# A change to a kernel

A Trainium2 kernel in raw Bass. Each change is traced through the code before it is run; then its result is given, and at the end why.

## The inputs

From the reference program:

~~~python
D_MODEL = 1024
BATCH = 1
SEQ = 512
DEPTH = 1
MIX_WIDTH = D_MODEL
MOBA_WIDTH = MIX_WIDTH // 2
MOBA_HEAD_DIM = 64
MOBA_HEADS = MOBA_WIDTH // MOBA_HEAD_DIM
MOBA_BLOCK = 256
MOBA_TOPK = 3
QUERY_CHUNK = 128
GDN_WIDTH = MIX_WIDTH - MOBA_WIDTH
GDN_HEAD_DIM = 128
GDN_HEADS = GDN_WIDTH // GDN_HEAD_DIM
GDN_CONV = 4
GDN_CHUNK = 64
IN_SPLITS = (MOBA_WIDTH,) * 4 + (GDN_WIDTH,) * 4 + (GDN_HEADS, GDN_HEADS)
IN_WIDTH = sum(IN_SPLITS)
RMS_EPS = 1e-6
NEG_INF = -1e30
CHUNK = 64
EPS = 1e-6
LRU_WIDTH = D_MODEL
LRU_HEADS = 8
LRU_HEAD_DIM = LRU_WIDTH // LRU_HEADS
LRU_CONV = 4
LRU_C = 8.0
CONV_WIDTH = D_MODEL
CONV_GROUPS = 8
CONV_K = 3
N_BRANCHES = 2
IN_COLS = 2 * LRU_WIDTH + 3 * CONV_WIDTH + N_BRANCHES * D_MODEL
PEER_HEADS = 8
PEER_NKEYS = 128
PEER_N = PEER_NKEYS * PEER_NKEYS
PEER_DKEY = 256
PEER_HALF = PEER_DKEY // 2
PEER_TOPK = 16
PEER_BLOCK = 128
_drawn_inputs = setup_inputs
def setup_inputs(seed=0):
    out = dict(first_inputs(seed))
    for name, value in second_inputs(seed + 1).items():
        if name != "x":
            out[name + "_2"] = value
    return out
def setup_inputs(seed=0):
    import zlib
    import numpy as np
    out = dict(_drawn_inputs(seed))
    spreads = {}
    factors = {'norm1_g_2': 2.831,
     'conv_a_b_2': 15.427,
     'b_a_2': 64.0,
     'b_x_2': 64.0,
     'norm2_g_2': 26.392,
     'final_g_2': 8.077}
    for name, (base, spread) in spreads.items():
        noise = np.random.default_rng([zlib.crc32(name.encode()), seed]).standard_normal(out[name].shape)
        drawn = base * np.exp(spread * noise) if base else spread * noise
        out[name] = __import__('jax').numpy.asarray(drawn.astype(out[name].dtype))
    for name, factor in factors.items():
        out[name] = (out[name] * factor).astype(out[name].dtype)
    return out
~~~

## The kernel

This version passes the check below. Parts that the changes do not touch are left out, as marked.

~~~python
from contextlib import ExitStack
from itertools import groupby
import concourse.bass as bass
from concourse import mybir
F32 = mybir.dt.float32
F32R = mybir.dt.float32r
BF16 = mybir.dt.bfloat16
U32 = mybir.dt.uint32
ALU = mybir.AluOpType
ACT = mybir.ActivationFunctionType
AX_X = mybir.AxisListType.X
P = 128
T = 512
TT = T // P
D = 1024
# ... lines 16 to 25 left out
G_CONV = 4
# ... lines 27 to 30 left out
PEER_HEADS, NKEYS, TOPK = 8, 128, 16
EXPERT_TILES = NKEYS
# ... lines 33 to 39 stand in the diff
                  ("conv_a_b", 8), ("b_a", 8), ("b_x", 8), ("conv_b", 24), ("lam", 8)):
    COLS[_name] = (_at, _n)
# ... lines 42 to 44 left out
class Chain:
    def __init__(self, eng, sem, i=None, per=0, done=0):
        self.eng, self.sem, self.i, self.per, self.n, self.done = eng, sem, i, per, 0, done
    def value(self):
        return self.done + self.n if self.i is None else self.i * self.per + (self.done + self.n)
    def add(self, ins):
        self.n += 1
        ins.then_inc(self.sem, 1)
    def wait(self):
        self.eng.wait_ge(self.sem, self.value())
    def __call__(self, ins):
        self.add(ins)
        self.wait()
    def end(self):
        assert self.i is None or self.n == self.per, (self.n, self.per)
def after(count):
    return count + 1
class Kit:
    def __init__(self, nc, ctx):
        self.nc, self.ctx, self.used, self.over = nc, ctx, [], []
    def sb(self, name, shape, dt=F32, ctx=None, side=None):
        return (ctx or self.ctx).enter_context(self.nc.sbuf_tensor(name, shape, dt, side=side))
    def sem(self, name):
        self.used.append(self.nc.alloc_semaphore(name=name))
        return self.used[-1]
    def credit(self):
        engines = (self.nc.sync, self.nc.scalar, self.nc.vector, self.nc.tensor)
        for n, sem in enumerate(self.used):
# ... lines 73 to 76 left out
        for _, group in groupby(enumerate(self.over), lambda at: at[1].num - at[0]):
            nums = [sem.num for _, sem in group]
            self.nc.gpsimd.sem_clear(range(nums[0], nums[-1] + 1))
        for sem in self.over:
# ... lines 81 to 94 left out
    def __init__(self, nc, k, tag, out, weight, xs, stat, rooted=False):
        self.k, self.out, self.w0, self.xs, self.stat, self.rooted = k, out, COLS[weight][0], xs, stat, rooted
        self.vec, self.sq, self.root, self.scaled, self.turned, self.his, self.los = (
            k.sem(f"{tag}_{n}") for n in ("vec", "sq", "root", "scaled", "turned", "hi", "lo"))
# ... lines 99 to 138 left out
def project_first(nc, k, io, src, w8, proj, gates, z_raw):
# ... lines 140 to 144 left out
    step = per * sections
    steps = Z_FROM // step
    pairs, unit_pairs = n_ch // 2, G_HEADS
    with ExitStack() as st:
# ... lines 149 to 173 left out
        rows = [k.sb(f"rows{n}", [P, P], ctx=st) for n in range(2)]
# ... lines 175 to 179 left out
        rows_in, other_rows_in, w8_in, ident_zero, ident_done, row_made, values_set, rows_turned, cols_done = (
# ... lines 181 to 191 left out
        late = proj[:, Q0:Q0 + DC, :].rearrange("p (t a) n -> p t (a n)", t=TT)
        norm = NormAndTurn(nc, k, "p_norm", src, "norm_pre", [late[:, t, :] for t in range(TT)], stat)
        with nc.Block() as block:
            @block.sync
            def _(sp):
                def load(i, b):
                    sp.dma_start(raw[b][:, :, :], w_dram[:, :, bass.ds(chunk(i) * P + b * SEC, SEC)]).then_inc(raw_in[b], 16)
# ... lines 199 to 236 left out
            def _(pe):
# ... lines 238 to 267 left out
                def body(i, convolved, square, scaled):
# ... lines 269 to 293 left out
            def _(act):
# ... lines 295 to 325 left out
                def body(i, convolved, square, scaled):
# ... lines 327 to 455 left out
        steps = [(p, b, qt) for p in range(2) for qt in range(TT) for b in range(2)]
# ... lines 457 to 615 left out
def delta_prepare(nc, k, qkv, gates, kept):
    beta, g = gates
    H = G_HEADS
    heads = lambda ap: ap.rearrange("p (h n) -> p h n", h=H)
    with ExitStack() as st:
        two = lambda name: [k.sb(f"d_{name}{a}", [P, H, P], ctx=st) for a in range(2)]
        qst, kst, vst, dec, at, m, mt, x, tmp = (two(n) for n in ("q", "k", "v", "dec", "at", "m", "mt", "x", "tmp"))
# ... lines 623 to 789 left out
def scan_gate_project(nc, k, io, gates, kept, qkv, mixed, z_proj, xt, x_raw, last_raw, stat_next, next_loads):
    hi, lo = xt
    beta, _ = gates
    H, half = G_HEADS, A_HEADS * A_DH
    o = mixed[:, :, half:D]
    heads = lambda ap: ap.rearrange("p (h n) -> p h n", h=H)
    order = (4, 5, 0, 1, 2, 3)
    with ExitStack() as st:
        late_w = [[k.sb(f"o1_{n}{c}", [P, D], F32R, ctx=st) for n in ("whi", "wlo")] for c in range(2, DC)]
        S = k.sb("s_S", [P, H, P], ctx=st)
# ... lines 800 to 829 left out
        with nc.Block() as block:
# ... lines 831 to 979 left out
                        dve.tensor_scalar(v, v, stat[:, 2, t * H + h:t * H + h + 1], None, ALU.mult).then_inc(s["scaled"], 1)
# ... lines 981 to 1036 left out
            def _(act):
# ... lines 1038 to 1100 left out
                for t in range(TT):
                    for n in range(2 * t, 2 * t + 2):
# ... lines 1103 to 1105 left out
                        act.activation(junk[n % 2], k.ps[n][:, :], ACT.Square,
                                       accum_out=halves[:, t, n % 2:n % 2 + 1]).then_inc(half_squared, 1)
# ... lines 1108 to 1176 left out
def mixers(nc, k, io, src, out, raw, split_to, out_raw):
# ... lines 1178 to 1181 left out
    with ExitStack() as st:
# ... lines 1183 to 1185 left out
        xc, r, ig, tau, den, e, a, mult, h, ge, vb, cv, yb, sa, sb_ = (work[:, n, :] for n in range(15))
# ... lines 1187 to 1193 left out
        VEC = 17
        w_out_in = k.sem("x_w_out_in")
        k.credit()
        norm = NormAndTurn(nc, k, "x_norm", src, "norm1",
                           [work[:, 2 * t:2 * t + 2, :].rearrange("p a n -> p (a n)") for t in range(TT)], k.norm_stat, rooted=True)
        with nc.Block() as block:
            @block.sync
            def _(sp):
                def load(i, first):
                    for n in range(7):
                        if not first:
                            sp.wait_ge(w_lo[n], after(i))
                            sp.dma_start(raw[n][:, :, :], w_dram[:, :, bass.ds(i * P + W_COLUMNS[n] * D, P)]).then_inc(raw_in[n], 16)
                        if n == XA:
                            if not first:
                                sp.wait_ge(s["i_ready"], after(i))
                            for j, name in enumerate(("w_a_2", "w_x_2")):
                                sp.dma_start(w_gate[:, j, :], io[name][0, bass.ds(i, 1), :, :].rearrange("a i j -> (a i) j")
                                             ).then_inc(s["gate_in"], 16)
# ... lines 1213 to 1219 left out
            def _(dve):
# ... lines 1221 to 1255 left out
                def head(i, more):
                    chain = Chain(dve, s["vec"], i, VEC, done=1)
# ... lines 1258 to 1380 left out
def choose_experts(nc, k, io, src, raw, chosen, rows, residual, acts, early_out):
    H, K, LOW = PEER_HEADS, TOPK, -3.0e38
# ... lines 1383 to 1385 left out
    steps = 4
    per = GROUPS // steps
    heads = H // steps
# ... lines 1389 to 1391 left out
    with ExitStack() as st:
# ... lines 1393 to 1397 left out
        rest = k.sb("k_rest", [P, TT * per, NKEYS], ctx=st)
# ... lines 1399 to 1414 left out
        sel = k.sb("k_sel", [P, 3, steps, pairs, K], ctx=st)
# ... lines 1416 to 1420 left out
        act_of = lambda e: u_act[e % 4][:, 0:DENSE] if e < EARLY - 2 else k.xh[:, 1, (e - EARLY + 2) * DENSE + P:(e - EARLY + 3) * DENSE + P]
        u_in, u_next_in = k.sems("k_u_in", 2), k.sem("k_u_next_in")
        u_turned, u_copied, u_low, u_product, u_made = (
            k.sem(f"k_{n}") for n in ("u_turned", "u_copied", "u_low", "u_product", "u_made"))
# ... lines 1425 to 1428 left out
        s = {n: k.sem(f"k_{n}") for n in names}
        def kept_order(i):
            return (2, 3, 0, 1) if i == steps - 1 else range(TT)
        def low(eng, sec):
            b = sec % 4
# ... lines 1434 to 1441 stand in the diff
        with nc.Block() as block:
            @block.sync
            def _(sp):
                for sec in range(sections):
# ... lines 1446 to 1448 left out
                    if sec == 1:
# ... lines 1450 to 1455 stand in the diff
                    if e >= 2:
                        sp.wait_ge(u_turned, after(e - 1))
                    sp.dma_start(u_raw[e % 2], u_dram[:, e, :]).then_inc(u_in[e % 2], 16)
# ... lines 1459 to 1461 left out
                for e in range(EARLY):
                    sp.wait_ge(u_made, after(e + 1))
                    sp.dma_start(acts[e], act_of(e)).then_inc(early_out[e % 4], 16)
# ... lines 1465 to 1474 left out
            def _(pe):
# ... lines 1476 to 1529 left out
                for e in range(EARLY):
                    pe.wait_ge(u_low, after(e + 1))
                    if e == EARLY - 1:
                        turn_chosen()
                    if e >= 2:
                        pe.wait_ge(u_made, after(e - 1))
                    else:
# ... lines 1537 to 1543 stand in the diff
            @block.scalar
            def _(act):
                def high(sec):
# ... lines 1547 to 1551 left out
                    act.activation(whi[b][:, :, :], raw[sec % 2][:, :, :], ACT.Copy).then_inc(w_hi[b], 1)
# ... lines 1553 to 1592 left out
                for e in range(EARLY):
# ... lines 1594 to 1597 left out
                    if e == EARLY - 1:
                        for t in range(LAST):
                            act.wait_ge(s["turned"], after(t + 1))
                            act.activation(chosen[:, :, t * P:(t + 1) * P], k.ps[2 + t][:, 0:3 * P].rearrange("p (n t) -> p n t", n=3), ACT.Copy)
                    act.wait_ge(u_product, after(e + 1))
                    if e >= 4:
# ... lines 1604 to 1612 stand in the diff
                    pool.wait_ge(u_copied, after(4 * (e + 1)))
                    pool.tensor_tensor(u_lo[e % 4], u_turn[e % 2], u_hi[e % 4].bitcast(F32), ALU.subtract).then_inc(u_low, 1)
# ... lines 1615 to 1620 stand in the diff
                low(dve, 1)
                dve.wait_ge(gain_in, after(16))
                dve.wait_ge(norm.scaled, TT)
                dve.tensor_tensor(rows["x"][:, :], xs[LAST], gain[:, :], ALU.mult).then_inc(row_made, 1)
                dve.wait_ge(row_made, after(1))
                for sec in range(2, 4):
                    low(dve, sec)
                for i in range(steps):
# ... lines 1629 to 1631 left out
                    for n, t in enumerate(kept_order(i)):
                        dve.wait_ge(s["sc_kept"], after(4 * (i + 1) + n + 1))
# ... lines 1634 to 1639 stand in the diff
                    order.wait()
                    dve.sem_inc(s["read"], 1)
                    for g in range(TT * per):
                        order.add(dve.max(top[:, g, 8:16], rest[:, g, :]))
# ... lines 1644 to 1671 left out
                    dve.tensor_tensor(best[:, i, :, :], best[:, i, :, :], largest[:, i, :].unsqueeze(2).to_broadcast([P, pairs, K]),
                                      ALU.subtract).then_inc(s["shifted"], 1)
# ... lines 1674 to 1677 left out
                    order(dve.scalar_tensor_tensor(out=last, in0=q, scalar=float(MID // 8), in1=r, op0=ALU.is_equal, op1=ALU.mult))
                    order.add(dve.tensor_tensor(rank[:, 0, :, :], rank[:, 0, :, :], last, ALU.add))
                    order(dve.tensor_tensor(r, r, last, ALU.subtract))
                    order(dve.tensor_tensor(rank[:, 1, :, :], rank[:, 1, :, :], r, ALU.add))
                    if i:
# ... lines 1683 to 1688 stand in the diff
                                                           in1=top_f[b][:, :, c].unsqueeze(2).to_broadcast([P, 2 * pairs, K]),
                                                           op0=ALU.is_equal, op1=ALU.mult))
                    order.wait()
                    dve.tensor_reduce(sel[:, 0:2, i, :, :].rearrange("p s m a -> p s (m a)"), all_picked, AX_X, ALU.add
# ... lines 1693 to 1702 left out
                dve.scalar_tensor_tensor(out=by_step(rows["index"][:, :]), in0=of_last(0), scalar=float(NKEYS), in1=of_last(1),
                                         op0=ALU.mult, op1=ALU.add).then_inc(rows_done, 1)
                dve.tensor_copy(by_step(rows["weight"][:, :]), of_last(2)).then_inc(rows_done, 1)
                for t in range(LAST):
                    for n in range(3):
                        ins = dve.tensor_copy(flat[:, (t * 3 + n) * P:(t * 3 + n + 1) * P].rearrange("p (i r) -> p i r", i=steps),
                                              sel[:, n, :, heads * t:heads * (t + 1), :].rearrange("p i h a -> p i (h a)"))
                        if t == LAST - 1 and n == 2:
                            order.wait()
# ... lines 1712 to 1717 stand in the diff
CHUNK_STEPS = CHUNK // TOK_TILE
# ... lines 1719 to 1727 stand in the diff
    v_dram = io["peer_v_2"][0].rearrange("(p c) d -> p c d", c=NKEYS)
    away = DENSE - P
    u_dram = io["peer_u_2"][0].rearrange("(p c) d -> p c d", c=NKEYS)
# ... lines 1731 to 1738 stand in the diff
        two = [k.sb(f"u_two{b}", [P, TOK_TILE, 2, P], F32R, ctx=st) for b in range(2)]
        match = k.sb("u_match", [P, TOK_TILE, P], ctx=st)
        weight_hi = k.sb("u_weight_hi", [P, DENSE], F32R, ctx=st)
        weight_lo = k.sb("u_weight_lo", [P, DENSE], ctx=st)
        uhi = [k.sb(f"u_hi{s}", [P, DC, P], F32R, ctx=st) for s in range(2)]
# ... lines 1744 to 1751 stand in the diff
            for c in range(CHUNKS):
                chunk(c)
                with eng.Fori(c * chunk_rounds, (c + 1) * chunk_rounds) as n:
                    body(n, c)
            if late_rounds:
                for n in range(spread_rounds, rounds):
                    late_rounds(n)
            else:
                with eng.Fori(spread_rounds, rounds - 1) as n:
                    body(n, None)
                body(rounds - 1, None)
        def ahead(n, u, by=1):
# ... lines 1764 to 1774 stand in the diff
        last_ga = [match[:, :, :].rearrange("p q n -> p (q n)")[:, 0:DENSE], weight_lo[:, :]]
        vhi, vlo = ([x[b][:, :, :].rearrange("p c n -> p (c n)") for b in range(2)] for x in (uhi, ulo))
        hhi = [one[b][:, :, :].rearrange("p q n -> p (q n)")[:, 0:DENSE] for b in range(2)]
        hlo = [two[b][:, :, :, :].rearrange("p q h n -> p (q h n)")[:, 0:DENSE] for b in range(2)]
        rest, gain = k.sb("v_residual", [P, TT, D], ctx=st), rows["slots"][PER]
        warm = k.sb("v_warm", [P, 1], ctx=st)
        v_in, ga_in, gg_in = (k.sems(f"v_{n}", PER) for n in ("in", "ga_in", "gg_in"))
        slot_v, slot_h = k.sems("v_split_slot", PER), k.sems("v_weighted_slot", PER)
        v = {n: k.sems(f"v_{n}", 2) for n in ("vhi_done", "hhi_done", "hlo_done", "used")}
        acted, weighed, summed = (k.sem(f"v_{n}") for n in ("acted", "weighed", "summed"))
# ... lines 1785 to 1790 left out
        row_in, piece_out = k.sems("u_row_in", SLOTS), k.sems("u_piece_out", 2)
        gain_in, res_in, closed, added, squared, rooted, vec, done, stored = (
            k.sem(f"v_{n}") for n in ("gain_in", "res_in", "closed", "added", "squared", "rooted", "vec", "done", "stored"))
# ... lines 1794 to 1796 left out
        inverted, scaled_last, last_done = (k.sem(f"v_{n}") for n in ("inverted", "scaled_last", "last_done"))
        total_of = rows["x"]
        with nc.Block() as block:
            @block.sync
            def _(sp):
                def load(n, u):
                    b, before = place(n, u)
                    sp.wait_ge(s["turned"][b], after(before * 2))
                    sp.dma_start(raw[b], u_dram[:, bass.ds((n * PER + (u + EARLY)) % EXPERT_TILES, 1), :].rearrange("p a d -> p (a d)")
                                 ).then_inc(s["raw_in"][b], 16)
                def load_v(n, u):
# ... lines 1808 to 1832 stand in the diff
                        sp.wait_ge(s["turned"][u - 2], after(2 * uses))
                    load_v(0, u)
                for u in range(PER):
                    sp.wait_ge(slot_v[u], after(1))
                    load_v(1, u)
                    if u == 0:
                        for b in range(2):
# ... lines 1840 to 1846 stand in the diff
                        sp.wait_ge(slot_v[u], after(n))
# ... lines 1848 to 1850 left out
                sp.wait_ge(done, 1)
                sp.dma_start(out_t[0], y[:, 0, :]).then_inc(stored, 16)
                sp.wait_ge(last_done, 1)
                sp.dma_start(out_t[LAST], y[:, LAST, :]).then_inc(stored, 16)
                for t in range(1, LAST):
                    sp.wait_ge(done, t + 1)
# ... lines 1857 to 1859 left out
            def _(pool):
                u_rows = io["peer_u_2"][0]
# ... lines 1862 to 1904 stand in the diff
                for n in range(P):
                    fetch_v(n)
                pool.wait_ge(gain_in, 16)
                pool.wait_ge(scaled_last, 1)
                pool.tensor_tensor(y[:, LAST, :], y[:, LAST, :], gain[:, :], ALU.mult).then_inc(last_done, 1)
            @block.tensor
            def _(pe):
# ... lines 1912 to 1919 left out
                def spread_tokens(step, b):
                    pe.wait_ge(one_done, after(step + 1))
                    pe.wait_ge(two_done, after(step * 2 + 2))
                    pe.wait_ge(spread_kept, after(step))
# ... lines 1924 to 1926 left out
                    mm.then_inc(spread_ready, 1)
                def multiply(n, u):
                    b, before = place(n, u)
                    pe.wait_ge(s["ga_done"][b], after(before))
                    for c in range(DC):
# ... lines 1932 to 1938 stand in the diff
                    for u in range(PER):
# ... lines 1940 to 1977 left out
            def _(dve):
                def low(n, u):
                    b, before = place(n, u)
                    for f in range(2):
                        dve.wait_ge(s["hi_done"][b], after(before * 2 + (f + 1)))
                        dve.tensor_tensor(ulo[b][:, 4 * f:4 * f + 4, :], k.ps[2 * b + f][:, :].rearrange("p (c n) -> p c n", c=4),
                                          uhi[b][:, 4 * f:4 * f + 4, :].bitcast(F32), ALU.subtract).then_inc(s["lo_done"][b], 1)
                def onehots(at, b):
                    keys = k.row[:, :].unsqueeze(1).to_broadcast([P, TOK_TILE, P])
                    picks = lambda n: chosen[:, n, at].unsqueeze(2).to_broadcast([P, TOK_TILE, P])
                    dve.tensor_tensor(one[b][:, :, :], keys, picks(0), ALU.is_equal).then_inc(one_done, 1)
                    dve.tensor_tensor(match[:, :, :], keys, picks(1), ALU.is_equal).then_inc(match_done, 1)
                def keep(c, step):
# ... lines 1991 to 2000 stand in the diff
                        if c is not None:
                            step = n * PER + u
# ... lines 2003 to 2018 stand in the diff
                dve.memset(chosen[:, :, DENSE:DENSE + TOK_TILE], 0.0).then_inc(weight_split, 1)
# ... lines 2020 to 2027 stand in the diff
                    u, h, n = i % PER, i % 2, i // PER
                    dve.wait_ge(ga_in[u], after(n * 16 + 16))
                    dve.wait_ge(gg_in[u], after(n * 16 + 16))
                    dve.tensor_tensor(h32[h][:, 0:away], v_ga[u][:, 0:away], gg[u][:, :], ALU.mult).then_inc(slot_h[u], 1)
                    dve.tensor_tensor(h32[h][:, away:DENSE], v_ga[u][:, away:DENSE], spread[:, i, :], ALU.mult).then_inc(slot_h[u], 1)
                def weigh_next(n, u):
                    to, at = (u + 1) % PER, (n * PER + (u + 1)) % EXPERT_TILES
                    more = (u + 1) // PER
                    dve.wait_ge(ga_in[to], after((n + more) * 16 + 16))
                    dve.wait_ge(gg_in[to], after((n + more) * 16 + 16))
# ... lines 2038 to 2041 left out
                def v_tile(n, u, more):
# ... lines 2043 to 2046 left out
                        dve.tensor_tensor(vlo[b], v_raw[u], vhi[b].bitcast(F32), ALU.subtract).then_inc(slot_v[u], 1)
                        dve.wait_ge(v["hhi_done"][b], after(before + 1))
                        dve.wait_ge(slot_h[u], after(n * 2 + 2))
                        dve.tensor_tensor(hlo[b], h32[b][:, :], hhi[b].bitcast(F32), ALU.subtract).then_inc(v["hlo_done"][b], 1)
                        dve.wait_ge(v_row_in[u], n * 16 + 16)
                        if isinstance(n, int) and n == u == 0:
                            dve.wait_ge(acted, after(1))
# ... lines 2054 to 2060 stand in the diff
                for u in range(PER):
                    v_tile(0, u, True)
                with dve.Fori(1, v_rounds - 1) as n:
# ... lines 2064 to 2067 left out
                chain = Chain(dve, vec)
# ... lines 2069 to 2095 left out
            def _(act):
# ... lines 2097 to 2103 left out
                def spread_high(c, step):
                    act.wait_ge(spread_ready, after(step + 1))
                    to, parts = places(c, step)
# ... lines 2107 to 2116 left out
                def body(n, c):
                    for u in range(PER):
                        if ahead(n, u):
                            high(n, u + 1)
                        else:
                            act.wait_ge(spread_ready, after(steps))
# ... lines 2123 to 2125 left out
                        to = ga[b]
                        if not ahead(n, u, half):
# ... lines 2128 to 2135 stand in the diff
                        act.dma_start(acts[bass.ds(n * PER + (u + EARLY), 1), :, :].rearrange("a p t -> (a p) t"), to
                                      ).then_inc(s["ga_out"][b], 16)
# ... lines 2138 to 2148 stand in the diff
                with act.Fori(1, v_rounds) as n:
                    for u in range(PER):
# ... lines 2151 to 2154 left out
                for i, t in enumerate(order):
                    if i == LAST:
                        act.wait_ge(inverted, 1)
                        act.activation(y[:, LAST, :], whole(LAST), ACT.Copy, scale=stat[:, 2, 0:1]).then_inc(scaled_last, 1)
# ... lines 2159 to 2168 left out
def build(nc, io, out):
    with ExitStack() as ctx:
        k = Kit(nc, ctx)
        banks = ctx.enter_context(nc.psum_tensor("bank", [P, 8 * T], F32))
        k.ps = [banks[:, b * T:(b + 1) * T] for b in range(8)]
# ... lines 2174 to 2178 left out
        k.xh = k.sb("xh", [P, TT, D])
# ... lines 2180 to 2183 left out
            k.ones = k.sb("ones", [P, P], ctx=st)
# ... lines 2185 to 2231 left out
        residual = nc.dram_tensor("residual", (P, TT, D), F32, kind="Internal").ap()
        acts = nc.dram_tensor("acts", (EXPERT_TILES, P, DENSE), F32, kind="Internal").ap()
        weights = nc.dram_tensor("weights", (EXPERT_TILES, P, DENSE - P), F32, kind="Internal").ap()
# ... lines 2235 to 2241 stand in the diff
            k.end_stage()
# ... lines 2243 to 2249 stand in the diff
_INS = ["x", "norm_pre_w", "w_in", "conv_w", "a_log", "dt_bias", "gdn_norm_w", "w_out", "norm_post_w", "norm1_g_2",
        "w_in_2", "conv_a_w_2", "conv_a_b_2", "w_a_2", "b_a_2", "w_x_2", "b_x_2", "lru_lambda_2", "conv_b_w_2",
        "w_out_2", "norm2_g_2", "peer_wq_2", "peer_subkeys_2", "peer_u_2", "peer_v_2", "final_g_2"]
def kernel(**inputs):
# ... lines 2254 to 2258 left out
    for name in _INS:
        a = _np.ascontiguousarray(inputs[name])
        arrays[f"in_{name}_dram"] = a
        io[name] = nc.dram_tensor(f"in_{name}_dram", a.shape, mybir.dt.from_np(a.dtype), kind="ExternalInput").ap()
# ... lines 2263 to 2266 left out
~~~

## The check

Each version is built for the chip and then run in the instruction-level simulator with its race detector on. The run must end, and the outputs must be finite and agree with the reference within bounds. A version can fail by a data race, a semaphore race, a deadlock, NaN or inf, wrong values, a read of memory that it has not written, or a refusal by the build. The simulator fills memory that was never written with NaN and refuses most reads of bytes that still belong to an earlier tile. The race detector takes semaphore waits and drains, with what follows from them, as order. Queue order serves between TensorE's matmuls and transposes, except in the row-tile case below; on another engine it does not order a compute instruction's write after an earlier compute instruction's read, whatever the distance. It also counts as data races, when nothing orders them, two engines on one PSUM bank and 32-partition quadrant, reads included; two matmuls from different row tiles of one tiling mode into one bank and quadrant; and two Pool instructions in which different Q7 cores both read or both write the same 16 partitions, the cores being counted from each operand's start partition. A wait on an engine's compute instruction covers its earlier compute instructions. Most reads of SBUF or PSUM bytes last written under another tensor's name are refused, padding included.

## Change 1, to the kernel above

~~~diff
--- before.py
+++ after.py
@@ -33,7 +33,10 @@
 EARLY = 24
 DENSE = T - P
 LAST = TT - 1
-SLOTS = 5
+SLOTS = 6
+ROWED = 32
+DOTTED = DENSE - ROWED
+LANES = P // ROWED
 GROUPS = 2 * PEER_HEADS
 COLS, _at = {}, 0
 for _name, _n in (("norm_pre", 8), ("norm1", 8), ("norm2", 8), ("conv", 48), ("conv_a", 32),
@@ -1434,8 +1437,12 @@
             eng.wait_ge(w_hi[b], after(sec // 4 + 1))
             eng.tensor_tensor(wlo[b][:, :, :], raw[sec % 2][:, :, :], whi[b][:, :, :].bitcast(F32), ALU.subtract
                               ).then_inc(w_lo[b], 1)
-        gain = k.sb("k_gain", [P, D], ctx=st)
-        gain_in, row_made, rows_done = k.sem("k_gain_in"), k.sem("k_row_made"), k.sem("k_rows_done")
+        gain = rows["xa"]
+        ones = k.sb("k_ones", [P, ROWED], ctx=st)
+        gain_in, row_made, rows_done, ones_made, quarter_made, quarters_in = (
+            k.sem(f"k_{n}") for n in ("gain_in", "row_made", "rows_done", "ones_made", "quarter_made", "quarters_in"))
+        own = slice(P - ROWED, P)
+        quarter = sel[own, :, :, :, :].rearrange("p s i m a -> p (s i m a)")[:, 0:D]
         k.credit()
         xs = [a[:, 8 * n:8 * n + 8, :].rearrange("p g n -> p (g n)") for a in (sc[0], rest) for n in range(2)]
         norm = NormAndTurn(nc, k, "k_norm", src, "norm2", xs, k.norm_stat, rooted=True)
@@ -1450,6 +1457,10 @@
                         sp.dma_start(sc[1][:, :, :], keys).then_inc(s["keys_in"], 16)
                         sp.dma_start(residual, k.xh[:, :, :]).then_inc(s["residual_out"], 16)
                         sp.dma_start(gain[:, :], io["norm2_g_2"].partition_broadcast(P)).then_inc(gain_in, 16)
+                sp.wait_ge(row_made, after(1))
+                sp.wait_ge(quarter_made, after(1))
+                for lane in range(LANES):
+                    sp.dma_start(rows["xa"][lane * ROWED:(lane + 1) * ROWED, :], quarter).then_inc(quarters_in, 16)
                 def load(e):
                     if e >= EARLY:
                         return
@@ -1537,7 +1548,7 @@
                         pe.wait_ge(s["sc_kept"], after(4 * steps + 1 + e))
                     for c in range(DC):
                         for w, x in ((u_hi, hi), (u_hi, lo), (u_lo, hi)):
-                            mm = pe.matmul(k.ps[6 + e % 2][:, 0:DENSE], w[e % 4][:, c * P:(c + 1) * P], x[:, c, 0:DENSE],
+                            mm = pe.matmul(k.ps[6 + e % 2][:, 0:DOTTED], w[e % 4][:, c * P:(c + 1) * P], x[:, c, 0:DOTTED],
                                            start=(c == 0 and w is u_hi and x is hi), stop=(c == DC - 1 and w is u_lo))
                     mm.then_inc(u_product, 1)
                     turn(e + 2)
@@ -1604,9 +1615,16 @@
                         act.wait_ge(early_out[e % 4], 16 * (e // 4))
                     if e == EARLY - 2:
                         act.wait_ge(s["reduced"], after(steps))
-                    act.activation(act_of(e), k.ps[6 + e % 2][:, 0:DENSE], ACT.Gelu_apprx_tanh).then_inc(u_made, 1)
+                    if e < 4 or e >= EARLY - 2:
+                        act.wait_ge(ones_made, after(1))
+                        act.activation(act_of(e)[:, DOTTED:DENSE], ones[:, :], ACT.Copy)
+                    act.activation(act_of(e)[:, 0:DOTTED], k.ps[6 + e % 2][:, 0:DOTTED], ACT.Gelu_apprx_tanh).then_inc(u_made, 1)
             @block.gpsimd
             def _(pool):
+                pool.wait_ge(gain_in, after(16))
+                pool.wait_ge(norm.scaled, TT)
+                pool.tensor_tensor(quarter, xs[LAST - 1][own, :], gain[own, :], ALU.mult).then_inc(quarter_made, 1)
+                pool.wait_ge(quarter_made, after(1))
                 for sec in range(4, sections):
                     low(pool, sec)
                 for e in range(EARLY):
@@ -1615,6 +1633,7 @@
             @block.vector
             def _(dve):
                 order = Chain(dve, s["vec"], done=1)
+                dve.memset(ones[:, :], 1.0).then_inc(ones_made, 1)
                 norm.scale(dve)
                 low(dve, 0)
                 norm.lows(dve)
@@ -1634,6 +1653,8 @@
                         for g in range(per * t, per * (t + 1)):
                             order.add(dve.max(top[:, g, 0:8], sc[b][:, g, :]))
                     order.wait()
+                    if i == 0:
+                        dve.wait_ge(quarter_made, after(1))
                     for g in range(TT * per):
                         order.add(dve.max_index(top_i[:, g, 0:8], top[:, g, 0:8], sc[b][:, g, :]))
                         order.add(dve.match_replace(rest[:, g, :], top[:, g, 0:8], sc[b][:, g, :], LOW))
@@ -1683,6 +1704,7 @@
                         dve.wait_ge(s["reduced"], after(i))
                     else:
                         dve.wait_ge(s["residual_out"], after(16))
+                        dve.wait_ge(quarters_in, after(16 * LANES))
                     order.wait()
                     for c in range(K):
                         order.add(dve.scalar_tensor_tensor(out=picked[:, :, :, c], in0=ranks, scalar=float(c),
@@ -1712,6 +1734,12 @@
                             ins.then_inc(s["sel_done"], 1)
                         else:
                             order.add(ins)
+                for lane in range(LANES):
+                    to, of_own = slice(lane * ROWED, (lane + 1) * ROWED), lambda n: (
+                        sel[own, n, lane, heads * (LAST - 1):heads * LAST, :].rearrange("p h a -> p (h a)"))
+                    dve.scalar_tensor_tensor(out=rows["index_a"][to, :], in0=of_own(0), scalar=float(NKEYS), in1=of_own(1),
+                                             op0=ALU.mult, op1=ALU.add).then_inc(rows_done, 1)
+                    dve.tensor_copy(rows["weight_a"][to, :], of_own(2)).then_inc(rows_done, 1)
 PER = 4
 TOK_TILE = 4
 CHUNK = 64
@@ -1719,9 +1747,15 @@
 CHUNKS = DENSE // CHUNK
 STORED = CHUNKS - P // CHUNK
 PIECES = 8
+DOTS = P + ROWED
+BOTH = 16
+AT_TILE = ((0,), (1, 2), (3,), (4, 5))
+ROWED_AT = {2: 0, 5: 1}
+LAST_AT = {0: 0, 1: 1, 3: 2, 4: 3}
 def fetch_row(pool, io_rows, rows, n, slot, slot_in):
-    pool.indirect_dma_start(rows["slots"][slot][:, :], None, io_rows, bass.IndirectOffsetOnAxis(ap=rows["index"][:, n:n + 1], axis=0)
-                            ).then_inc(slot_in[slot], 16)
+    fetch_at(pool, io_rows, rows["index"][:, n:n + 1], rows["slots"][slot], slot_in[slot])
+def fetch_at(pool, io_rows, index, to, arrived):
+    pool.indirect_dma_start(to, None, io_rows, bass.IndirectOffsetOnAxis(ap=index, axis=0)).then_inc(arrived, 16)
 def expert_products(nc, k, io, src, chosen, rows, acts, early_out, weights, spread, residual, out):
     hi, lo = src
     out_t = out[0].rearrange("(t p) d -> t p d", p=P)
@@ -1731,8 +1765,9 @@
     steps = DENSE // TOK_TILE
     tiles = EXPERT_TILES - EARLY
     rounds, spread_rounds, chunk_rounds = tiles // PER, steps // PER, CHUNK_STEPS // PER
-    late_from = spread_rounds * SLOTS
+    late_from = BOTH * len(LAST_AT) + (spread_rounds - BOTH) * SLOTS
     late = (P - late_from) // (rounds - spread_rounds)
+    dots_done = spread_rounds * SLOTS
     with ExitStack() as st:
         raw = [k.xh[:, 2 + b, :] for b in range(2)]
         one = [k.sb(f"u_one{b}", [P, TOK_TILE, P], F32R, ctx=st) for b in range(2)]
@@ -1744,8 +1779,8 @@
         ulo = [k.sb(f"u_lo{s}", [P, DC, P], F32R, ctx=st) for s in range(2)]
         names = ("raw_in", "turned", "hi_done", "lo_done", "product", "ga_done", "ga_out")
         s = {n: k.sems(f"u_{n}", 2) for n in names}
-        weight_split, one_done, match_done, two_done, spread_ready, high_kept, spread_kept, dot_done = (
-            k.sem(f"u_{n}") for n in ("weight_split", "one_done", "match_done", "two_done", "spread_ready", "high_kept",
+        ones_set, rowed_ready, rowed_vec, weight_split, one_done, match_done, two_done, spread_ready, high_kept, spread_kept, dot_done = (
+            k.sem(f"u_{n}") for n in ("ones_set", "rowed_ready", "rowed_vec", "weight_split", "one_done", "match_done", "two_done", "spread_ready", "high_kept",
                                       "spread_kept", "dot_done"))
         half, uses = PER // 2, tiles // 2
         def loop(eng, body, chunk=lambda c: None, late_rounds=None):
@@ -1764,11 +1799,17 @@
             return u + by < PER or not isinstance(n, int) or n < rounds - 1
         def place(n, u):
             return u % 2, n * half + u // 2
+        def last_rank(g):
+            n, at = g // SLOTS, g % SLOTS
+            return n * len(LAST_AT) + LAST_AT[at] if n < BOTH else g - BOTH * len(ROWED_AT)
+        def last_dot(slot):
+            return max(g for g in range(DOTS) if g % SLOTS == slot) + 1
         def places(c, step):
             slots = bass.ds(step * TOK_TILE + (c % 2 * CHUNK - c * CHUNK), TOK_TILE)
             return spread[:, :, slots], k.two_banks[3].rearrange("p (q h n) -> p h n q", q=TOK_TILE, h=2)
         v_raw = [k.xh[:, u, :] for u in range(PER)]
-        v_ga = [k.sb(f"v_ga{u}", [P, DENSE], ctx=st) for u in range(PER)]
+        v_ga = [*(k.sb(f"v_ga{u}", [P, DENSE], ctx=st)[:, :] for u in range(2)),
+                *(rows["xa"][:, b * DENSE:(b + 1) * DENSE] for b in range(2))]
         gg = [k.sb(f"v_gg{u}", [P, away], ctx=st) for u in range(PER)]
         h32 = [k.sb(f"v_h{b}", [P, DENSE], ctx=st) for b in range(2)]
         ga = [k.xh[:, 1, b * T:b * T + DENSE] for b in range(2)]
@@ -1808,25 +1849,34 @@
                     sp.dma_start(v_raw[u], v_dram[:, bass.ds(n * PER + u, 1), :].rearrange("p a d -> p (a d)")).then_inc(v_in[u], 16)
                 def load_weighting(n, u):
                     at = bass.ds(n * PER + u, 1)
-                    sp.dma_start(v_ga[u][:, :], acts[at, :, :].rearrange("a p t -> (a p) t")).then_inc(ga_in[u], 16)
+                    sp.dma_start(v_ga[u], acts[at, :, :].rearrange("a p t -> (a p) t")).then_inc(ga_in[u], 16)
                     sp.dma_start(gg[u][:, :], weights[at, :, :].rearrange("a p t -> (a p) t")).then_inc(gg_in[u], 16)
-                with sp.Fori(0, spread_rounds) as n:
-                    for u in range(PER):
-                        load(n, u + 2)
-                sp.dma_start(rest[:, :, :], residual).then_inc(res_in, 16)
-                with sp.Fori(spread_rounds, rounds - 1) as n:
-                    for u in range(PER):
-                        load(n, u + 2)
-                for u in range(PER - 2):
-                    load(rounds - 1, u + 2)
+                def store(c, piece):
+                    at, slot = piece * (NKEYS // PIECES), c % 2 * CHUNK
+                    if piece == 0:
+                        sp.wait_ge(spread_kept, after(CHUNK_STEPS * (c + 1)))
+                    sp.dma_start(weights[at:at + NKEYS // PIECES, :, c * CHUNK:(c + 1) * CHUNK].rearrange("n p t -> p n t"),
+                                 spread[:, at:at + NKEYS // PIECES, slot:slot + CHUNK]).then_inc(piece_out[c % 2], 16)
+                for i in range(tiles):
+                    if i + 2 < tiles:
+                        load(i // PER, i % PER + 2)
+                    c, piece = i // CHUNK_STEPS - 1, i % CHUNK_STEPS - 2
+                    if 0 <= c < STORED and 0 <= piece < PIECES:
+                        store(c, piece)
+                    if i == steps:
+                        sp.dma_start(rest[:, :, :], residual).then_inc(res_in, 16)
                 for n in range(4):
                     sp.wait_ge(early_out[n], 16 * (EARLY // 4))
                 for c in range(2):
                     sp.wait_ge(piece_out[c], 16 * PIECES * ((STORED + 1 - c) // 2))
                 for u in range(PER):
+                    if u == 2:
+                        sp.wait_ge(dot_done, after(BOTH * SLOTS))
                     load_weighting(0, u)
                 for u in range(PER):
-                    if u == 1:
+                    if u == 0:
+                        sp.wait_ge(dot_done, after(last_dot(SLOTS - 1)))
+                    elif u == 1:
                         for b in range(2):
                             sp.wait_ge(s["ga_out"][b], after(16 * (uses - 1)))
                     elif u >= 2:
@@ -1840,7 +1890,7 @@
                             sp.wait_ge(s["ga_out"][b], after(16 * uses))
                     sp.wait_ge(slot_h[u], after(2))
                     load_weighting(1, u)
-                sp.wait_ge(dot_done, after(P))
+                sp.wait_ge(dot_done, after(DOTS))
                 sp.dma_start(gain[:, :], io["final_g_2"].partition_broadcast(P)).then_inc(gain_in, 16)
                 with sp.Fori(2, v_rounds) as n:
                     for u in range(PER):
@@ -1862,43 +1912,40 @@
                 def weigh(step):
                     b, tok = step % 2, slice(step * TOK_TILE, (step + 1) * TOK_TILE)
                     pool.wait_ge(match_done, after(step + 1))
+                    if step == DOTTED // TOK_TILE:
+                        pool.wait_ge(weight_split, after(5))
                     if step >= 2:
                         pool.wait_ge(spread_ready, after(step - 1))
                     for h, part in enumerate((weight_hi[:, tok].bitcast(F32), weight_lo[:, tok])):
                         pool.tensor_tensor(two[b][:, :, h, :], match[:, :, :], part.unsqueeze(2).to_broadcast([P, TOK_TILE, P]),
                                            ALU.mult).then_inc(two_done, 1)
-                def fetch(n):
-                    if n >= P:
+                def fetch(g):
+                    if g >= DOTS:
                         return
-                    if n >= SLOTS:
-                        pool.wait_ge(dot_done, after(n - SLOTS + 1))
-                    fetch_row(pool, u_rows, rows, n, n % SLOTS, row_in)
-                def store(c, piece):
-                    at, slot = piece * (NKEYS // PIECES), c % 2 * CHUNK
-                    if piece == 0:
-                        pool.wait_ge(spread_kept, after(CHUNK_STEPS * (c + 1)))
-                    pool.dma_start(weights[at:at + NKEYS // PIECES, :, c * CHUNK:(c + 1) * CHUNK].rearrange("n p t -> p n t"),
-                                   spread[:, at:at + NKEYS // PIECES, slot:slot + CHUNK]).then_inc(piece_out[c % 2], 16)
-                for n in range(SLOTS):
-                    fetch(n)
+                    if g >= SLOTS:
+                        pool.wait_ge(dot_done, after(g - SLOTS + 1))
+                    at = g % SLOTS
+                    if g >= BOTH * SLOTS or at in LAST_AT:
+                        fetch_row(pool, u_rows, rows, last_rank(g), at, row_in)
+                    else:
+                        n = g // SLOTS * len(ROWED_AT) + ROWED_AT[at]
+                        fetch_at(pool, u_rows, rows["index_a"][:, n:n + 1], rows["slots"][at], row_in[at])
+                for g in range(SLOTS):
+                    fetch(g)
                 pool.wait_ge(weight_split, after(3))
                 weigh(0)
                 fetched = SLOTS
                 for i in range(tiles):
                     if i + 1 < steps:
                         weigh(i + 1)
-                    c, piece = i // CHUNK_STEPS - 1, i % CHUNK_STEPS - 2
-                    if 0 <= c < STORED and 0 <= piece < PIECES:
-                        store(c, piece)
                     u = i % PER
-                    for _ in range((2 if u == PER - 1 else 1) if i < steps else (late // 2 if u % 2 == 0 else 0)):
+                    for _ in range(len(AT_TILE[u]) if i < steps else (late // 2 if u % 2 == 0 else 0)):
                         fetch(fetched)
                         fetched += 1
                 v_rows = io["peer_v_2"][0]
                 def fetch_v(n):
                     if n < PER:
-                        last_dot = max(j for j in range(P) if j % SLOTS == n)
-                        pool.wait_ge(dot_done, after(last_dot + 1))
+                        pool.wait_ge(dot_done, after(last_dot(n)))
                     else:
                         pool.wait_ge(summed, after(n - PER + 2))
                     fetch_row(pool, v_rows, rows, n, n % PER, v_row_in)
@@ -1932,7 +1979,7 @@
                         if c % 4 == 0:
                             pe.wait_ge(s["lo_done"][b], after(before * 2 + (c // 4 + 1)))
                         for w, x in ((uhi, hi), (uhi, lo), (ulo, hi)):
-                            mm = pe.matmul(k.ps[4 + b][:, 0:DENSE], w[b][:, c, :], x[:, c, 0:DENSE],
+                            mm = pe.matmul(k.ps[4 + b][:, 0:DOTTED], w[b][:, c, :], x[:, c, 0:DOTTED],
                                            start=(c == 0 and w is uhi and x is hi), stop=(c == DC - 1 and w is ulo))
                     mm.then_inc(s["product"][b], 1)
                 def body(n, c):
@@ -1991,10 +2038,29 @@
                     dve.wait_ge(high_kept, after(step + 1))
                     to, parts = places(c, step)
                     dve.tensor_tensor(to, to, parts[:, 1, :, :], ALU.add).then_inc(spread_kept, 1)
-                def dot(n, slot, count):
+                def dot(n, slot, count, x="x", to="dot"):
                     dve.wait_ge(row_in[slot], count * 16)
-                    dve.scalar_tensor_tensor(out=rows["slots"][slot][:, :], in0=rows["slots"][slot][:, :], scalar=1.0, in1=rows["x"][:, :],
-                                             op0=ALU.mult, op1=ALU.mult, accum_out=rows["dot"][:, bass.ds(n, 1)]).then_inc(dot_done, 1)
+                    dve.scalar_tensor_tensor(out=rows["slots"][slot], in0=rows["slots"][slot], scalar=1.0, in1=rows[x][:, :],
+                                             op0=ALU.mult, op1=ALU.mult, accum_out=rows[to][:, bass.ds(n, 1)]).then_inc(dot_done, 1)
+                def dots(n, c, u):
+                    for at in AT_TILE[u]:
+                        if c * chunk_rounds >= BOTH:
+                            dot(n * SLOTS + (at - BOTH * len(ROWED_AT)), at, n + 1)
+                        elif at in LAST_AT:
+                            dot(n * len(LAST_AT) + LAST_AT[at], at, n + 1)
+                        else:
+                            dot(n * len(ROWED_AT) + ROWED_AT[at], at, n + 1, "xa", "dot_a")
+                def rowed_weights(c):
+                    if c != CHUNKS - 1:
+                        return
+                    chain = Chain(dve, rowed_vec, done=1)
+                    dve.wait_ge(rowed_ready, after(1))
+                    chain(dve.tensor_tensor(rows["dot_a"][:, :], rows["dot_a"][:, :], rows["weight_a"][:, :], ALU.mult))
+                    chain(dve.transpose(chosen[:, 2, DOTTED:DENSE], rows["dot_a"][:, :]))
+                    dve.tensor_copy(weight_hi[:, DOTTED:DENSE], chosen[:, 2, DOTTED:DENSE]).then_inc(weight_split, 1)
+                    dve.wait_ge(weight_split, after(4))
+                    dve.tensor_tensor(weight_lo[:, DOTTED:DENSE], chosen[:, 2, DOTTED:DENSE], weight_hi[:, DOTTED:DENSE].bitcast(F32),
+                                      ALU.subtract).then_inc(weight_split, 1)
                 def body(n, c):
                     for u in range(PER):
                         low(n, u + 1)
@@ -2003,16 +2069,20 @@
                             dve.wait_ge(spread_ready, after(step))
                             dve.wait_ge(two_done, after(step * 2 + 2))
                             onehots(bass.ds(step * TOK_TILE + TOK_TILE, TOK_TILE), (u + 1) % 2)
-                            dot(n * SLOTS + u, u, n + 1)
+                            dots(n, c, u)
                             keep(c, step)
-                    dot(n * SLOTS + PER, PER, n + 1)
                 def late_rounds(n):
+                    if n == spread_rounds:
+                        dve.wait_ge(two_done, after(2 * steps))
+                        dve.wait_ge(match_done, after(steps + 1))
+                        for b in range(2):
+                            dve.memset(last_ga[b][:, DOTTED:DENSE], 1.0).then_inc(ones_set, 1)
                     for u in range(PER):
                         if ahead(n, u):
                             low(n, u + 1)
                         for v in range(late // 2 if u % 2 == 0 else 0):
-                            j = late_from + (n - spread_rounds) * late + u // 2 * (late // 2) + v
-                            dot(j, j % SLOTS, j // SLOTS + 1)
+                            g = dots_done + (n - spread_rounds) * late + u // 2 * (late // 2) + v
+                            dot(last_rank(g), g % SLOTS, g // SLOTS + 1)
                 dve.tensor_copy(weight_hi[:, :], chosen[:, 2, 0:DENSE]).then_inc(weight_split, 1)
                 dve.wait_ge(weight_split, after(1))
                 dve.tensor_tensor(weight_lo[:, :], chosen[:, 2, 0:DENSE], weight_hi[:, :].bitcast(F32), ALU.subtract).then_inc(weight_split, 1)
@@ -2020,8 +2090,12 @@
                 dve.wait_ge(weight_split, after(3))
                 low(0, 0)
                 onehots(slice(0, TOK_TILE), 0)
-                loop(dve, body, late_rounds=late_rounds)
-                dve.wait_ge(dot_done, after(P))
+                for n in range(2, 4):
+                    dve.wait_ge(early_out[n], 16 * (EARLY // 4))
+                for b in range(2):
+                    dve.memset(ga[b][:, DOTTED:DENSE], 1.0).then_inc(ones_set, 1)
+                loop(dve, body, rowed_weights, late_rounds)
+                dve.wait_ge(dot_done, after(DOTS))
                 dve.wait_ge(res_in, 16)
                 dve.tensor_copy(total_of[:, :], rest[:, LAST, :]).then_inc(summed, 1)
                 def weigh(i):
@@ -2054,7 +2128,7 @@
                             dve.tensor_tensor(rows["dot"][:, :], rows["dot"][:, :], rows["weight"][:, :], ALU.mult).then_inc(weighed, 1)
                             dve.wait_ge(weighed, after(1))
                         dve.wait_ge(summed, after(n * PER + (u + 1)))
-                        dve.scalar_tensor_tensor(out=total_of[:, :], in0=rows["slots"][u][:, :], scalar=rows["dot"][:, bass.ds(n * PER + u, 1)],
+                        dve.scalar_tensor_tensor(out=total_of[:, :], in0=rows["slots"][u], scalar=rows["dot"][:, bass.ds(n * PER + u, 1)],
                                                  in1=total_of[:, :], op0=ALU.mult, op1=ALU.add).then_inc(summed, 1)
                 dve.wait_ge(spread_kept, after(steps))
                 weigh(0)
@@ -2128,8 +2202,9 @@
                             to = last_ga[b]
                             act.wait_ge(match_done, after(steps + 1))
                             act.wait_ge(two_done, after(2 * steps))
+                            act.wait_ge(ones_set, after(4))
                         act.wait_ge(s["ga_out"][b], after(before * 16))
-                        act.activation(to, k.ps[4 + b][:, 0:DENSE], ACT.Gelu_apprx_tanh).then_inc(s["ga_done"][b], 1)
+                        act.activation(to[:, 0:DOTTED], k.ps[4 + b][:, 0:DOTTED], ACT.Gelu_apprx_tanh).then_inc(s["ga_done"][b], 1)
                         if c is not None:
                             spread_high(c, n * PER + u)
                         act.wait_ge(s["ga_done"][b], after(before + 1))
@@ -2138,11 +2213,13 @@
                 def chunk(c):
                     if c >= 2:
                         act.wait_ge(piece_out[c % 2], 16 * PIECES * (c // 2))
+                    if c * chunk_rounds == BOTH:
+                        act.wait_ge(dot_done, after(BOTH * SLOTS))
+                        act.activation(rows["dot_a"][:, :], rows["dot_a"][:, :], ACT.Gelu_apprx_tanh).then_inc(rowed_ready, 1)
                 high(0, 0)
-                for n in range(2, 4):
-                    act.wait_ge(early_out[n], 16 * (EARLY // 4))
+                act.wait_ge(ones_set, after(2))
                 loop(act, body, chunk)
-                act.wait_ge(dot_done, after(P))
+                act.wait_ge(dot_done, after(DOTS))
                 act.activation(rows["dot"][:, :], rows["dot"][:, :], ACT.Gelu_apprx_tanh).then_inc(acted, 1)
                 for u in range(1, PER):
                     split(0, u)
@@ -2235,7 +2312,8 @@
         with ExitStack() as st:
             chosen = k.sb("chosen", [P, 3, DENSE + TOK_TILE], ctx=st)
             rows = {"x": k.sb("row_x", [P, D], ctx=st), "index": k.sb("row_index", [P, P], U32, ctx=st),
-                    "weight": k.sb("row_weight", [P, P], ctx=st)}
+                    "weight": k.sb("row_weight", [P, P], ctx=st), "xa": k.sb("row_xa", [P, D], ctx=st),
+                    "index_a": k.sb("row_index_a", [P, ROWED], U32, ctx=st), "weight_a": k.sb("row_weight_a", [P, ROWED], ctx=st)}
             xt = (k.sb("xt3_hi", [P, DC, T], F32R, ctx=st), k.sb("xt3_lo", [P, DC, T], F32R, ctx=st))
             early_out = [nc.alloc_semaphore(name=f"early_out{n}") for n in range(4)]
             choose_experts(nc, k, io, xt, q_raw, chosen, rows, residual, acts, early_out)
@@ -2243,7 +2321,8 @@
             q_right.close()
             spread = k.sb("u_spread", [P, NKEYS, P], ctx=st)
             rows["dot"] = k.sb("row_dot", [P, P], ctx=st)
-            rows["slots"] = [k.sb(f"row_slot{n}", [P, D], ctx=st) for n in range(SLOTS)]
+            rows["dot_a"] = k.sb("row_dot_a", [P, ROWED], ctx=st)
+            rows["slots"] = [*(k.sb(f"row_slot{n}", [P, D], ctx=st)[:, :] for n in range(SLOTS - 1)), k.xh[:, 0, :]]
             expert_products(nc, k, io, xt, chosen, rows, acts, early_out, weights, spread, residual, out)
             k.end_stage()
             k.begin()
~~~

### Trace

1. Hunks in order.
- Constants: `SLOTS` 5 to 6, `ROWED` 32, `DOTTED` 352, `LANES` 4.
- choose_experts: gain moves into `rows["xa"]`; `ones`, three semaphores and `quarter` (sel, partitions 96-127) are new. SP copies quarter to four lanes of xa. The product and Gelu shrink to 352 columns, with a tail of ones. Pool makes quarter. DVE gets two waits and the `index_a`/`weight_a` writes.
- expert_products: `DOTS` = 160, `AT_TILE`, `fetch_at`; `v_ga[2:4]` lie in xa, and slot 5 is `k.xh[:, 0, :]`. Stores move from Pool to SP. New `rowed_weights`, tail memsets, ACT Gelu of `dot_a`, and `ones_set` in place of ACT's early_out waits.
- build: xa, index_a, weight_a, dot_a.

2. Numbers: steps = 384/4 = 96, tiles = 104, rounds = 26, spread_rounds = 24. late_from = 16*4 + 8*6 = 112; late = 16//2 = 8; dots_done = 144, and 144 + 16 = 160 = DOTS. Rowed rows: 16 rounds * 2 = 32. Ranks: g = 0..95 gives 0..63, g = 96 gives 64, g = 159 gives 127. In `dots`, n = 16, at = 0 gives 96 - 32 = 64, the same as `last_rank(96)`. Every column of `dot` and `dot_a` is written once.

3. xa in choose_experts. The gain DMA fills it; DVE reads it for row x (`row_made`), Pool for quarter. SP waits `row_made, after(1)` and `quarter_made, after(1)` before overwriting it. Could SP's wait stall its own producers? It stands after the sections loop, and the gain load went out at sec 1. row_made needs only norm, gain_in and low 0 and 1. Pool's quarter precedes its low(4), and needs gain_in and norm.scaled, not a later section. No cycle.

4. quarter. sel has 3*4*8*16 = 1536 elements if pairs = TT*heads = 8; the first 1024 are planes 0 and 1. Their later writer is the `tensor_reduce` into `sel[:, 0:2, i]`. At i = 0 DVE waits `quarters_in, after(16 * LANES)` = 65, the credit plus four full DMAs, so the reads are over. The source xs[2] is the first half of rest; `match_replace` overwrites rest only after `dve.wait_ge(quarter_made, after(1))`. Does Pool's 32-partition operand clash with full-width Pool work? Cores count from start partition 96, so other cores touch those partitions; the following `pool.wait_ge(quarter_made, after(1))` orders it.

5. Early tails. For e < 4, and for e = 22 and 23, ACT copies ones into columns 352-383, then Gelu increments u_made. A wait on the later ACT instruction covers the copy. u_act buffers keep their tail for e = 4..21, since later Gelus write 0:352. The matmul writes 0:352 and Gelu reads just that.

6. index_a. Lane i, row tok, column h*16+a takes `sel[96+tok, n, i, 4 + h, a]`. Both inputs start at partition 96, one quadrant, so the VectorE hang rule of the Trainium skill is not met; the output starts at 0, 32, 64 or 96. The wait that orders sel's reduce before these reads is among left-out lines ahead of the `rows["index"]` write; this read follows it.

7. Fetch and dot. Pool fetches g = 0..5, then fetch(g) waits dot_done after(g - 5), which is dot g - 6 done. At tile i it fetches len(AT_TILE[u]) rows: 6 + 144 = 150 by tile 95; the late ones reach 160. row_in[slot] is awaited at (g//6 + 1)*16, one fetch per slot per round. Could Pool's fetch at tile i block weigh and so DVE? DVE's step i runs onehots(i+1), then dots, then keep(i); weigh(i) was issued before fetch(i - 1). Nothing loops. Round-15 rows were fetched during round 14.

8. Rowed weights. ACT at chunk(4) waits dot_done after(96): dots of rounds 0-15. These need nothing of ACT's round 16; tile 64's high is issued in ACT's round 15. Gelu of dot_a increments rowed_ready. DVE at chunk 5 (step 80) waits it, multiplies and waits, transposes and waits. A 32x32 block transpose gives out[lane*32+r, tok] = in[lane*32+tok, r]; flat's layout i*32+r is what chosen holds, so tokens 352-383 match. The VectorE page gives exactly this per-block transpose.

9. Hazards there. chosen[:, 2] was read for weight_hi and weight_lo under weight_split waits after(1) and after(3), so the rewrite is ordered. onehots reads planes 0 and 1. The weight tails become weight_split 4 and 5; Pool at step 352/4 = 88 waits after(5), and earlier weigh steps read columns below 352. DVE reaches step 80 without step 88, so no cycle.

10. Tail ones in expert_products. ga sits at xh[:,1,0:384] and 512:896; acts 22 and 23 leave from 128:896. DVE waits early_out[2] and [3] at 96, memsets, and increments ones_set twice; ACT waits after(2). low(0,0) needs high(0,0), which ACT issues before that wait. last_ga tails: DVE at n = 24 waits two_done after(192) and match_done after(97), so Pool is done reading weight_lo and match; ACT waits ones_set after(4). Each DMA of 384 columns follows ga_done, hence the tail.

11. Slot 5 and xa reuse. load_v(0,0) writes xh[:,0] after `last_dot(5)` = 156, whose g = 155 is the last with g % 6 = 5. xa receives v_ga[2], v_ga[3] only after dot_done after(96), its last reader. v rows take slots 0-3 after 157..160; gain takes slot 4 after 160. Names stay xh and row_xa, so no foreign-name read.

12. Stores on SP. Chunk c is stored at tiles 16(c+1)+2 to +9, piece 0 waiting spread_kept after 16(c+1), three steps behind tiles already loaded. ACT at chunk(2) needs piece_out[0] = 128: issued by tile 25, ahead of tile 32. load's last call is i = 101, giving n = 25, u = 3. The first two loads are in left-out lines, untouched.

13. Space in expert_products, by named tensors: before, 208944 bytes (xh 16384, xt 32768, spread 65536, slots 20480, residual 16384, and the rest). Change: +4096 + 256 + 128 - 3072 = +1408, so 210352 against about 212,800. About 2,450 bytes remain for unprinted tensors such as ident, row and stat; k.row and an identity take 1024. The whole total cannot be formed. In choose_experts the change is +384.

14. Semaphores: three more in choose_experts, all made before `k.credit()` and awaited with after(); row_in stays uncredited, as `count * 16` expects. The names tuple's credit is left out, but dot_done beside the new names uses after().

15. Weighing: no unordered access, cycle or unwritten read was found. The riskiest new access is the reuse of sel's own rows as quarter, closed by `dve.wait_ge(quarters_in, after(16 * LANES))`; second is the rewrite of the weight tails, closed by `pool.wait_ge(weight_split, after(5))`. Residual risk lies in SBUF space. The forecast is a pass.

Verdict before the run: it passes the check (chance of passing: 82 in 100).

### Result

The version passed the check.

## Why change 1 passed

A near version failed with a data race:

~~~text
RaceCondition: Serialization hazard (Pool instruction with Q7 core 0 reading SBUF partitions 96-111 then Pool instruction with Q7 core 6 reading SBUF partitions 96-111): the earlier instruction is Pool instruction #165 and engine Pool is only synchronized with Pool instructions through #164 when the current instruction issues; two Q7 cores both reading, or both writing, the same 16 SBUF partitions at the same time can corrupt data and hang the Pool engine (seen on trn2 hardware). Make the Pool engine wait for the earlier instruction's completion before it issues the current one.
Earlier instruction:
[cut]
~~~

From that version to this one:

~~~diff
--- before.py
+++ after.py
@@ -1625,4 +1625,5 @@
                 pool.wait_ge(norm.scaled, TT)
                 pool.tensor_tensor(quarter, xs[LAST - 1][own, :], gain[own, :], ALU.mult).then_inc(quarter_made, 1)
+                pool.wait_ge(quarter_made, after(1))
                 for sec in range(4, sections):
                     low(pool, sec)
~~~

Pool's new instruction is the easiest place to break: `pool.tensor_tensor(quarter, xs[LAST - 1][own, :], gain[own, :], ALU.mult)`. Its operands begin at partition 96, so Q7 core 0 serves partitions 96-111. The next Pool work, `low(pool, sec)` from section 4 on, uses full-width operands, where core 6 serves 96-111.

The GPSIMD page says consecutive Pool instructions are not a barrier between Q7 cores. The check's own text counts two cores reading the same 16 partitions as a data race. What separates them is `pool.wait_ge(quarter_made, after(1))`, directly after the instruction; quarter_made rises when it completes, and `after` adds one to the count.

The near version lacked only that line. Its message names core 0, then core 6, both reading 96-111, with Pool synchronized only through #164 while the earlier instruction is #165. The message is cut, so #165 is likely the quarter product and the later one the first `low`.

The reuse of sel and rest is closed elsewhere: `dve.wait_ge(quarters_in, after(16 * LANES))` before the reduce into sel, and `dve.wait_ge(quarter_made, after(1))` before `match_replace` writes rest.

On a chip. No chip run of this version is shown, and a pass in the simulator leaves that open.

The trace in hindsight. The forecast was right. Step 4 decided it: it asked whether the operand starting at partition 96 clashes with full-width Pool work, and closed the question with the wait whose absence the near version shows to be fatal. The byte count of step 13 leaves out the 4 bytes of the printed `v_warm`. The pass settles the doubt of step 13: with `v_warm` the named tensors come to 210356 bytes and leave about 2,450 below about 212,800, and the unprinted tensors fit, since the build went through. It also settles, for the simulator, the sel wait left open in step 6, and the first two loads in step 12 and the credit in step 14, which rested on left-out lines.

To carry over. When a Pool compute instruction on a partition slice is added next to full-width Pool work, count its Q7 cores from the slice's start partition and check for a wait on its completion before the next Pool instruction that touches those partitions.
